# A change to a kernel

A Trainium2 kernel in raw Bass. Each change is traced through the code before it is run; then its result is given, and at the end why.

## The inputs

From the reference program:

~~~python
D_MODEL = 1024
BATCH = 1
SEQ = 256
DEPTH = 2
MEM_LEN = 256
HEAD_DIM = 64
LRU_WIDTH = 256
LRU_BLOCKS = 4
LRU_BLOCK = LRU_WIDTH // LRU_BLOCKS
CONV_WIDTH = 4
LRU_C = 8.0
FOX_HEADS = 8
FOX_WIDTH = FOX_HEADS * HEAD_DIM
RET_HEADS = 4
RET_WIDTH = RET_HEADS * HEAD_DIM
MIX_WIDTH = LRU_WIDTH + FOX_WIDTH + RET_WIDTH
SPLIT_SIZES = (LRU_WIDTH, LRU_WIDTH, FOX_WIDTH, FOX_WIDTH, FOX_WIDTH, FOX_HEADS, RET_WIDTH, RET_WIDTH, RET_WIDTH, RET_WIDTH)
IN_WIDTH = sum(SPLIT_SIZES)
CROSS_HEADS = 4
CROSS_HEAD_DIM = D_MODEL // CROSS_HEADS
D_FF = ((8 * D_MODEL + 3 * 256 - 1) // (3 * 256)) * 256
Q_BLOCK = 128
RET_CHUNK = 128
ROPE_THETA = 10000.0
EPS = 1e-6
NSA_HEADS = 8
NSA_KV_HEADS = 2
CMP_LEN = 32
CMP_STRIDE = 16
CMP_HIDDEN = 256
SLC_LEN = 64
SLC_TOPN = 16
NSA_WINDOW = 512
FORCE_SCORE = 1e4
SB_HEADS = 4
SWA_HEADS = 4
SWA_KV_HEADS = 2
SWA_WINDOW = 128
NUM_BUCKETS = 32
MAX_DISTANCE = 128
N_BIAS_HEADS = NSA_HEADS + SWA_HEADS
D_FF_2 = 2816
NORM_EPS = 1e-6
def setup_inputs(seed=0):
    out = dict(first_inputs(seed))
    for name, value in second_inputs(seed + 1).items():
        if name != "x":
            out[name + "_2"] = value
    return out
def setup_inputs(seed=0):
    import zlib
    import numpy as np
    out = dict(_drawn_inputs(seed))
    spreads = {}
    factors = {'post_mix_g': 2.709,
     'b_rg': 8.0,
     'b_ig': 8.0,
     'pre_cross_g': 3.152,
     'post_cross_g': 2.76,
     'pre_ffn_g': 2.673,
     'post_ffn_g': 3.909,
     'ffn1_norm_2': 8.0,
     'mix_norm_2': 8.0,
     'nsa_q_norm_2': 8.0,
     'nsa_k_norm_2': 8.0,
     'nsa_cmp_k_w1_2': 2.901,
     'nsa_cmp_k_w2_2': 2.865,
     'swa_q_norm_2': 8.0,
     'swa_k_norm_2': 8.0,
     'swa_sinks_2': 42.338,
     'ffn2_norm_2': 8.0}
    for name, (base, spread) in spreads.items():
        noise = np.random.default_rng([zlib.crc32(name.encode()), seed]).standard_normal(out[name].shape)
        drawn = base * np.exp(spread * noise) if base else spread * noise
        out[name] = __import__('jax').numpy.asarray(drawn.astype(out[name].dtype))
    for name, factor in factors.items():
        out[name] = (out[name] * factor).astype(out[name].dtype)
    return out
~~~

## The kernel

This version passes the check below. Parts that the changes do not touch are left out, as marked.

~~~python
import numpy as np
import concourse.bass as bass
from concourse import mybir
F32 = mybir.dt.float32
F32R = mybir.dt.float32r
BF16 = mybir.dt.bfloat16
I32 = mybir.dt.int32
ACT = mybir.ActivationFunctionType
ALU = mybir.AluOpType
AX = mybir.AxisListType
P = 128
D = 1024
KT = D // P
S = 256
ST = S // P
DEPTH = 2
HD = 64
EPS = 1e-6
# ... lines 19 to 45 left out
def columns(**widths):
    at, out = 0, {}
# ... lines 48 to 60 left out
class Signal:
    def __init__(self, nc, name, step=1):
        self.sem, self.step, self.n = nc.alloc_semaphore(name), step, 0
    def at(self, n):
        assert n > 0
        return self.sem, self.step * n
    def next(self):
        self.n += 1
        return self.sem, self.step
    def last(self):
        return self.at(self.n)
def build(nc, A):
    T, AC, V, G, SY = nc.tensor, nc.scalar, nc.vector, nc.gpsimd, nc.sync
# ... lines 74 to 100 left out
    sq = sb("sq", [P, KT, S])
# ... lines 102 to 105 left out
    root, rinv = sb("root", [P, 2, S]), sb("rinv", [P, 2, S])
    scale, scale_col = sb("scale", [P, S]), sb("scale_col", [P, 4])
# ... lines 108 to 113 left out
    avg = sb("avg", [P, P])
# ... lines 115 to 123 left out
    bank = [nc.alloc_psum_tensor(f"bank{i}", [P, 512], F32)[:, :] for i in range(8)]
    two = lambda b: b.rearrange("p (a s) -> p a s", a=2)
    dense = [two(bank[0]), two(bank[1])]
    acc = [two(bank[i]) for i in range(2, 6)]
    misc = [two(bank[6]), two(bank[7])]
    flat = lambda t: t.rearrange("p a s -> p (a s)")
    root_f, rinv_f = flat(root), flat(rinv)
    eps, one = eps_t[:, 0:1], eps_t[:, 1:2]
    scale_2 = scale.unsqueeze(1).broadcast_to([P, 2, S])
    c = lambda name: con[:, CON[name]]
    small_1 = lambda name: small[:, SM1[name]]
# ... lines 135 to 169 left out
    zt, spt = ([t[:, 384 * h:384 * (h + 1)] for h in range(4)] for t in (zts, spts))
    sig = lambda name, step=1: Signal(nc, name, step)
    loaded = [sig(f"loaded{r}", 16) for r in range(RING)]
    hi_done, lo_done, half_used = sig("hi_done"), sig("lo_done"), sig("half_used")
    got_con, got_x, got_mem, got_pos = (sig(n, 16) for n in ("got_con", "got_x", "got_mem", "got_pos"))
    got_small, got_bias, wrote_vec, got_table = (
        sig(n, 16) for n in ("got_small", "got_bias", "wrote_vec", "got_table"))
    skewed = sig("skewed", 16)
    stored = sig("stored", 16)
# ... lines 179 to 187 stand in the diff
    proj_out, rows_out, kv_out, cross_out = (sig(n) for n in ("proj_out", "rows_out", "kv_out", "cross_out"))
    f_read, f_abs, f_exp, f_min, f_ln, c_ready, c_made, c_read = (
        sig(n) for n in ("f_read", "f_abs", "f_exp", "f_min", "f_ln", "c_ready", "c_made", "c_read"))
    conv_made, lru_gated, lam_ln, lam_scaled, decay_made, root_in, gelu_made, lru_made, lru_hi = (
        sig(n) for n in ("conv_made", "lru_gated", "lam_ln", "lam_scaled", "decay_made", "root_in", "gelu_made",
                         "lru_made", "lru_hi"))
    scores_made, scores_read, max_made, exp_made, probs_made, turned, probT_made, probT_made2, values_made = (
        sig(n) for n in ("scores_made", "scores_read", "max_made", "exp_made", "probs_made", "turned",
                         "probT_made", "probT_made2", "values_made"))
    scores_low, scores_high, values_low, values_high = (
        sig(n) for n in ("scores_low", "scores_high", "values_low", "values_high"))
    y_hi_made, y_made = sig("y_hi_made"), sig("y_made")
    scores_side, values_side = (scores_low, scores_high), (values_low, values_high)
    sel_scores_made, win_scores_made, sel_read, win_read, nsa_values_low, nsa_values_high, nsa_hi, nsa_y = (
        sig(n) for n in ("sel_scores_made", "win_scores_made", "sel_read", "win_read",
                         "nsa_values_low", "nsa_values_high", "nsa_hi", "nsa_y"))
    nsa_values_side = (nsa_values_low, nsa_values_high)
    swa_scores_low, swa_scores_high, swa_values_low, swa_values_high, swa_hi, swa_y, sb_values_low, sb_values_high = (
        sig(n) for n in ("swa_scores_low", "swa_scores_high", "swa_values_low", "swa_values_high", "swa_hi", "swa_y",
# ... lines 207 to 210 left out
        sig(n) for n in ("rot_turned", "rot_made", "ret_scores", "ret_decayed", "ret_values", "ret_copied",
                         "ret_mean", "ret_centred", "ret_squared"))
    ret_var, ret_rooted, ret_gate, ret_normed, ret_hi, ret_made = (
        sig(n) for n in ("ret_var", "ret_rooted", "ret_gate", "ret_normed", "ret_hi", "ret_made"))
    wg_ready, mix_out, mix_rows, head_sq, head_mean, head_root, head_normed = (
        sig(n) for n in ("wg_ready", "mix_out", "mix_rows", "head_sq", "head_mean", "head_root", "head_normed"))
    blocks_copied, blocks_made, cmp_hi, cmp_split, cmp_hidden, cmp_turned, cmp_copied, cmp_made, cmp_out = (
        sig(n) for n in ("blocks_copied", "blocks_made", "cmp_hi", "cmp_split", "cmp_hidden", "cmp_turned", "cmp_copied", "cmp_made",
                         "cmp_out"))
    kc_mean, kc_root, kc_normed, gate_made, gate_copied, gate_turned, gate_ready, gates_out = (
        sig(n) for n in ("kc_mean", "kc_root", "kc_normed", "gate_made", "gate_copied", "gate_turned", "gate_ready",
                         "gates_out"))
    mix_read7 = sig("mix_read7")
    sb_scores, sb_abs, sb_ln, sb_strict, sb_sums, sb_less, sb_w, sb_hi, sb_y = (
        sig(n) for n in ("sb_scores", "sb_abs", "sb_ln", "sb_strict", "sb_sums", "sb_less", "sb_w",
                         "sb_hi", "sb_y"))
    branch_gate, branch_read, branch_sum, merged_hi, merged = (
        sig(n) for n in ("branch_gate", "branch_read", "branch_sum", "merged_hi", "merged"))
    def slot_end(name):
        return half_used.at(2 * SLOT_AT[name] + 2)
    def down_end(f, b):
        if b % 2 == 0:
            return down_made.at(2 * f + b // 2 + 1)
        return half_used.at(2 * SLOT_AT[(f, "down", 0)] + FT * (b + 1) // HK)
    def wo_end(block, l, b):
        return half_used.at(2 * SLOT_AT[(block, l, "wo2")] + b + 1)
    def norm_no(L, k, add=False):
        n = 1 + 6 * L + 2 * k + add if L < DEPTH else 1 + 6 * DEPTH + 3 * (L - DEPTH) + k
        return n if n > 1 else 0
    added = [norm_no(L, k, True) for L in range(DEPTH) for k in range(3)]
    by_pairs = [norm_no(L, k) for L in range(DEPTH) for k in (1, 2)] + [norm_no(DEPTH, 0)]
    def sums_before(n):
        return 3 * n - len([a for a in added if a < n]) - 3 * len([a for a in by_pairs if a < n])
    def tensor_program():
# ... lines 245 to 248 left out
        def keep_busy(n, free, out):
            if free:
                T.wait_ge(*free)
            for _ in range(n):
                T.matmul(out[:, 0, :], ones.bitcast(BF16)[:, 0:P], ones.bitcast(BF16), start=True, stop=True)
# ... lines 254 to 262 left out
        def pair_of_squares(n, b):
            T.wait_ge(*squared.at(4 * n + b + 1))
            for k in (2 * b, 2 * b + 1):
                m = T.matmul(misc[0][:, 0, :], avg, sq[:, k, :], start=k == 0, stop=k == KT - 1, skip_group_check=True)
            if b == 3:
                m.then_inc(*mean_made.next())
# ... lines 269 to 304 left out
        def out_by_halves(at, out, parts, ready, then=None):
            for i in range(4):
                if ready[i]:
                    T.wait_ge(*ready[i])
# ... lines 309 to 317 left out
        def mean_square(n, out):
            T.wait_ge(*summed.at(sums_before(n) + 3))
            for k in range(2):
                m = T.matmul(out, avg, sq[:, k, :], start=k == 0, stop=k == 1)
            return m
        def norm_scale(n, by_rows=False):
            if n == 0:
                T.wait_ge(*consts_set.at(5))
            m = mean_square(n, misc[0][:, 0, :])
            if by_rows:
                for rt in range(ST):
                    for k in range(2):
                        m = T.matmul(misc[1][:, 0, rt:rt + 1], sq[:, k, rt * P:(rt + 1) * P], avg[:, 0:1],
                                     start=k == 0, stop=k == 1)
            m.then_inc(*mean_made.next())
        def norm_add(n):
            for b, ready in ((0, summed.at(sums_before(n) + 2)), (3, squared.at(4 * n + 4))):
                T.wait_ge(*ready)
# ... lines 336 to 341 stand in the diff
        def causal_turn(dst, src):
            for to, frm in ((0, S), (1, 0), (2, P)):
                m = T.transpose(dst[:, to * P:(to + 1) * P], src[:, frm:frm + P], c("ident"))
            return m
        def first_weights(name):
            return lo_done.at(2 * SLOT_AT[name] + 1)
        def ffn(f, fed, n, then):
            slot_T((f, "gate", 0), dense[0], xn_hi, xn_lo, fed=fed, squares=n if n in by_pairs else None)
            if n not in by_pairs:
                norm_scale(n)
# ... lines 352 to 370 left out
        for L in range(DEPTH):
# ... lines 372 to 377 left out
            for n, name in enumerate(["fk0", "fk1", "rq", "rk", "rg", "lx", "ly"]):
                T.wait_ge(*proj_out.at(9 * L + n + 1))
                slot_T(at(name), dense[n % 2], xn_hi, xn_lo)
                if L == 0 and n == 0:
                    T.wait_ge(*got_bias.at(3))
                    T.matmul(bank[5][0:12, 0:VEC], tbl34, onehot, start=True, stop=True).then_inc(*vec_made.next())
                    mean_square(1, misc[0][:, 0, :]).then_inc(*mean_made.next())
# ... lines 385 to 495 left out
            def cross_values(h):
# ... lines 497 to 499 left out
                for dt in range(2):
                    for kt in range(2):
                        m = T.matmul(misc[h % 2][:, dt, :], mem_kv[4 + h][:, kt, dt * P:(dt + 1) * P],
                                     fox_probT[h][:, kt * S:(kt + 1) * S], start=kt == 0, stop=kt == 1)
                m.then_inc(*values_made.next())
            for h in range(4):
                cross_scores(h)
            cross_turn(0)
            for h in range(3):
                cross_turn(h + 1)
                cross_values(h)
            cross_values(3)
            T.wait_ge(*y_made.at(8 * L + 6))
# ... lines 513 to 523 stand in the diff
            ffn(DEPTH + 2 * l, 3 * L, norm_no(L, 0), at("nq0"))
            def project(n, form=slot_T, **how):
                if n == 8:
                    T.wait_ge(*mix_out.at(7 * l + 7))
                elif n == 9:
                    T.wait_ge(*mix_rows.at(3 * l + 1))
                else:
                    T.wait_ge(*mix_out.at(7 * l + n - 1))
                form(at(("nq0", "nq1", "nk", "nc", "sq", "sk", "wq", None, "nv", "sv")[n]), dense[n % 2], xn_hi, xn_lo, **how)
            slot_T(at("nq0"), dense[0], xn_hi, xn_lo, fed=3 * L + 1)
            norm_scale(norm_no(L, 1), True)
# ... lines 535 to 599 left out
            T.matmul(misc[0][:, 1, 0:N_CMP], c("blk"), k_root, start=True, stop=True).then_inc(*kc_mean.next())
# ... lines 601 to 650 left out
            def nsa_turn(n):
# ... lines 652 to 661 left out
                T.transpose(bank[6][0:N_CMP, P:S], sel[:, CL], c("ident")).then_inc(*turned.next())
            def nsa_values(p):
# ... lines 664 to 669 left out
                for b in range(2):
                    for kt, cols, frm in ((0, slice(0, S), slice(0, S)), (1, slice(P, S), slice(S, S + P))):
                        for n in (0, 1):
                            v = proj[:, 8, kt, b * P + n * HD:b * P + (n + 1) * HD]
                            T.matmul(bank[7][group_rows(n), cols], v, probT[n][:, b, frm], start=b == kt == 0, stop=False,
                                     skip_group_check=True)
# ... lines 676 to 778 left out
    def scalar_program():
        own = sig("act_own")
        def split_hi(name, parts=(0, 1)):
            for m in [2 * SLOT_AT[name] + part for part in parts]:
# ... lines 783 to 785 left out
                AC.activation(w_hi[m % RING], raw[m % RING], ACT.Copy).then_inc(*hi_done.next())
# ... lines 787 to 791 left out
        def square_pair(src, b):
            AC.activation(sq[:, pair_of(b), :], src, ACT.Square).then_inc(*squared.next())
        def in_pair(i, gain, b):
# ... lines 795 to 798 left out
            AC.activation(xn_hi[:, 2 * b, :], x[:, 2 * b, :], ACT.Copy, scale=gain[:, 2 * b:2 * b + 1])
            AC.activation(xn_hi[:, 2 * b + 1, :], x[:, 2 * b + 1, :], ACT.Copy, scale=gain[:, 2 * b + 1:2 * b + 2]
                          ).then_inc(*in_hi.next())
        def norm_in(i, gain, pairs=range(4)):
            if 0 in pairs:
                load_sqrt()
            for b in pairs:
                in_pair(i, gain, b)
                square_pair(x[:, pair_of(b), :], b)
        def norm_scale(n, by_rows=False):
            AC.wait_ge(*mean_made.at(n + 1))
            i = AC.activation(root[:, 0, :], misc[0][:, 0, :], ACT.Sqrt, bias=eps)
# ... lines 811 to 828 stand in the diff
        def ffn(f, i, gain, n, pairs, beside):
            def silu(j):
                AC.wait_ge(*gate_read.at(FB * f + j + 1))
                AC.activation(act_t, act_t, ACT.Silu).then_inc(*silu_made.next())
            def hidden(j):
                AC.wait_ge(*up_read.at(FB * f + j + 1))
                AC.activation(hid_hi[:, 2 * j:2 * j + 2, :], act_t, ACT.Copy).then_inc(*hid_hi_made.next())
            norm_in(i, gain, pairs)
            ahead((f, "gate", 0))
            norm_scale(n)
# ... lines 839 to 854 left out
        def memory_step(name):
# ... lines 856 to 859 left out
            elif name == "fk1":
                AC.wait_ge(*vec_made.at(1))
                AC.activation(vec_sb, bank[5][0:12, 0:VEC], ACT.Copy, scale=8.0).then_inc(*vec_copied.next())
                AC.wait_ge(*mean_made.at(2))
                AC.activation(root[:, 1, :], misc[0][:, 0, :], ACT.Sqrt, bias=eps).then_inc(*rooted.next())
            elif name in ("rq", "rk", "rg", "lx"):
                b = ("rq", "rk", "rg", "lx").index(name)
                AC.wait_ge(*mem_normed.at(b + 1))
                AC.activation(mem_hi[:, pair_of(b), :], xn[:, pair_of(b), :], ACT.Copy).then_inc(*mem_hi_done.next())
# ... lines 869 to 872 left out
        for L in range(DEPTH):
# ... lines 874 to 876 left out
            if L:
                AC.wait_ge(*small_ready.at(L))
# ... lines 879 to 884 left out
            def out_rows(n, name):
                AC.wait_ge(*slot_end(at(name)))
# ... lines 887 to 891 left out
            AC.activation(f8[:, 1, :], f8[:, 0, :], ACT.Abs, bias=small[0:8, SM1["fox_b"]]).then_inc(*f_abs.next())
            AC.activation(stat[:, 0, 0:2], small_1("lam"), ACT.Abs).then_inc(*own.next())
            AC.wait_ge(*f_abs.last())
            AC.activation(f8[:, 1, :], f8[:, 1, :], ACT.Exp, scale=-1.0).then_inc(*f_exp.next())
            AC.wait_ge(*own.last())
            AC.activation(stat[:, 0, 0:2], stat[:, 0, 0:2], ACT.Exp, scale=-1.0).then_inc(*own.next())
            AC.wait_ge(*f_exp.last())
            AC.activation(f8[:, 1, :], f8[:, 1, :], ACT.Ln, bias=one[0:8]).then_inc(*f_ln.next())
            AC.wait_ge(*own.last())
            AC.activation(stat[:, 0, 0:2], stat[:, 0, 0:2], ACT.Ln, bias=one).then_inc(*lam_ln.next())
# ... lines 902 to 907 left out
            def read_memory_slot(n):
                AC.wait_ge(*slot_end(at(f"ck{n}" if n < 4 else f"cv{n - 4}")))
                AC.activation(mem_kv[n], dense[n % 2], ACT.Copy).then_inc(*kv_out.next())
# ... lines 911 to 932 left out
            AC.activation(y_hi[:, 0:2, :], lru_h, ACT.Copy).then_inc(*lru_hi.next())
# ... lines 934 to 941 left out
            def fox_copy(h):
# ... lines 943 to 945 left out
                AC.activation(fox_probT[h % 4][:, 0:384], fox_bank(h)[:, 0:384], ACT.Copy).then_inc(*probT_made.next())
            def fox_out(p):
                for side in values_side:
                    AC.wait_ge(*side.at(4 * L + p + 1))
                AC.activation(y_hi[:, 2 + p, :], misc[p % 2][:, 0, :], ACT.Copy).then_inc(*y_hi_made.next())
# ... lines 951 to 972 left out
            AC.activation(root_f, bank[7], ACT.Sqrt, bias=eps).then_inc(*ret_rooted.next())
# ... lines 974 to 977 left out
            AC.activation(y_hi[:, 6:8, :], lru_u, ACT.Copy).then_inc(*ret_hi.next())
# ... lines 979 to 988 left out
            def cross_exps(h):
                s4 = fox_stat(h)
                AC.wait_ge(*max_made.at(head + h + 1))
                for rt in range(2):
                    i = AC.activation(fox_logit[h][:, rt * S:(rt + 1) * S], acc[h][:, rt, :], ACT.Exp,
                                      bias=s4[:, 1, rt:rt + 1], scale=0.0625, accum_out=s4[:, 2, rt:rt + 1])
                i.then_inc(*exp_made.next())
            def cross_copy(h):
                AC.wait_ge(*turned.at(head + h + 1))
                AC.activation(fox_probT[h], flat(acc[h]), ACT.Copy).then_inc(*probT_made.next())
            def cross_heads_out(h):
                AC.wait_ge(*values_made.at(4 * L + h + 1))
                AC.activation(y_hi[:, 2 * h:2 * h + 2, :], misc[h % 2], ACT.Copy).then_inc(*y_hi_made.next())
            for h in range(4):
                cross_exps(h)
            cross_copy(0)
            ahead(at("co0"))
            for h in range(3):
                cross_copy(h + 1)
                cross_heads_out(h)
# ... lines 1009 to 1020 stand in the diff
            if l == 0:
                AC.wait_ge(*got_small.at(L + 1))
            def next_in(i, gain, ready=None):
                def pair(b):
                    if b == 0 and ready:
                        AC.wait_ge(*ready)
                    norm_in(i, gain, range(b, b + 1))
                return pair
            if l == 0:
                ffn(DEPTH, 3 * L, next_2("ffn1"), norm_no(L, 0), range(4),
                    next_in(3 * L + 1, small_2("mix"), small_ready.at(L)))
            else:
                ffn(DEPTH + 2 * l, 3 * L, small_2("ffn1"), norm_no(L, 0), range(3, 4), next_in(3 * L + 1, small_2("mix")))
            norm_in(3 * L + 1, small_2("mix"), range(3, 4))
            def squares(n, tiles, ready):
                AC.wait_ge(*ready)
                if n >= 4:
                    AC.wait_ge(*head_mean.at(5 * l + n - 3))
                AC.activation(sq[:, 2 * (n % 4):2 * (n % 4) + tiles.shape[1], :], tiles, ACT.Square).then_inc(*head_sq.next())
            def head_norm(n, w):
# ... lines 1041 to 1043 left out
                AC.activation(root_f[:, 0:w * S], bank[4 + n % 2][:, 0:w * S], ACT.Sqrt, bias=eps).then_inc(*head_root.next())
# ... lines 1045 to 1056 left out
            def cmp_blocks(which):
                AC.wait_ge(*blocks_made.at(2 * l + which + 1))
                AC.activation(cmp_parts[which][0], blocks, ACT.Copy).then_inc(*cmp_hi.next())
            def cmp_hidden_of(which):
                AC.wait_ge(*slot_end(at(("k", "v")[which] + "1")))
# ... lines 1062 to 1066 left out
            def cmp_out_of(which):
                AC.wait_ge(*cmp_made.at(2 * l + which + 1))
                if which:
                    AC.activation(vc, misc[1][0:N_CMP, 0, 0:P], ACT.Copy).then_inc(*cmp_out.next())
                else:
                    AC.activation(kc, misc[0][:, 0, 0:N_CMP], ACT.Copy)
                    AC.activation(k_root, misc[0][:, 0, 0:N_CMP], ACT.Square).then_inc(*cmp_out.next())
            def out_rows(slot, name):
                AC.wait_ge(*slot_end(at(name)))
                for rt in range(ST):
                    i = AC.activation(proj[:, slot, rt, :], dense[slot % 2][:, rt, :], ACT.Copy,
                                      scale=scale_col[:, rt:rt + 1])
                i.then_inc(*mix_rows.next())
            ahead(at("nq0"))
            AC.wait_ge(*slot_end(at("nq0")))
# ... lines 1082 to 1103 left out
            for rt in range(ST):
                i = AC.activation(proj[:, 7, 1, rt * P:(rt + 1) * P], dense[1][:, 1, rt * P:(rt + 1) * P], ACT.Copy,
                                  scale=scale_col[:, rt:rt + 1])
# ... lines 1107 to 1118 left out
            AC.activation(k_root, misc[0][:, 1, 0:N_CMP], ACT.Sqrt, bias=eps).then_inc(*kc_root.next())
            AC.wait_ge(*gate_made.at(l + 1))
            AC.activation(gates_T, bank[5][0:24, 0:S], ACT.Copy).then_inc(*gate_copied.next())
# ... lines 1122 to 1124 left out
            for rt in range(2):
                i = AC.activation(gate24[:, rt, :], bank[5][:, S + rt * 24:S + (rt + 1) * 24], ACT.Sigmoid,
                                  scale=scale_col[:, rt:rt + 1])
            i.then_inc(*gate_ready.next())
            head = 12 * L
            def stick_exp(h):
# ... lines 1131 to 1133 left out
                AC.activation(spt[h], src, ACT.Abs, scale=0.125).then_inc(*sb_abs.next())
                AC.wait_ge(*sb_abs.last())
                AC.activation(spt[h], spt[h], ACT.Exp, scale=-1.0).then_inc(*own.next())
# ... lines 1137 to 1144 left out
            def nsa_copy(h):
# ... lines 1146 to 1151 left out
                AC.activation(probT[h % 2][:, 0, 0:384], bank[4][:, 0:384], ACT.Copy).then_inc(*probT_made.next())
            def nsa_out(p):
                for side in nsa_values_side:
                    AC.wait_ge(*side.at(4 * l + p + 1))
                AC.activation(y_hi[:, p, :], bank[7][:, 0:S], ACT.Copy).then_inc(*nsa_hi.next())
# ... lines 1157 to 1173 left out
            AC.activation(spts, spts, ACT.Ln, bias=one).then_inc(*sb_ln.next())
# ... lines 1175 to 1184 left out
            def swa_copy(h):
# ... lines 1186 to 1188 left out
                AC.activation(probT[0][:, h % 2, 0:384], bank[4][:, 0:384], ACT.Copy).then_inc(*probT_made.next())
            def swa_out(p):
                for side in swa_values_side:
                    AC.wait_ge(*side.at(2 * l + p + 1))
                AC.activation(y_hi[:, 6 + p, :], bank[6][:, 0:S], ACT.Copy).then_inc(*swa_hi.next())
# ... lines 1194 to 1198 left out
            def stick_out(h):
                for side in sb_values_side:
                    AC.wait_ge(*side.at(2 * l + h // 2 + 1))
                AC.activation(y_hi[:, 4 + h // 2, :], bank[7][:, 0:S], ACT.Copy).then_inc(*sb_hi.next())
# ... lines 1203 to 1222 left out
            for b in range(4):
# ... lines 1224 to 1228 left out
                AC.activation(merged_in_hi[:, 2 * b:2 * b + 2, :], sq[:, 0:2, :], ACT.Copy).then_inc(*merged_hi.next())
            beside = next_in(3 * L + 2, small_2("ffn2"))
# ... lines 1231 to 1236 left out
            beside = next_in(3 * (L + 1), small_2("ffn1"), small_ready.at(L + 1)) if l + 1 < DEPTH else lambda b: None
            ffn(DEPTH + 2 * l + 1, 3 * L + 2, small_2("ffn2"), norm_no(L, 2), range(3, 4), beside)
    def vector_program():
        own = sig("dve_own")
        roots = [0]
        def next_root():
            roots[0] += 1
            V.wait_ge(*rooted.at(roots[0]))
# ... lines 1245 to 1252 left out
        def low_half(lo, src, hi, ready, to):
            V.wait_ge(*ready)
            V.tensor_tensor(lo, src, hi.bitcast(F32), ALU.subtract).then_inc(*to.next())
        def add_squares(n, pairs):
            for b in pairs:
                V.wait_ge(*squared.at(4 * n + b + 1))
                if b > 1:
                    V.wait_ge(*summed.at(sums_before(n) + b - 1))
                V.tensor_tensor(sq[:, 0:2, :], sq[:, 0:2, :], sq[:, pair_of(b), :], ALU.add).then_inc(*summed.next())
        def in_pair(i, gain, b):
            V.wait_ge(*in_hi.at(4 * i + b + 1))
            for k in (2 * b, 2 * b + 1):
                m = V.scalar_tensor_tensor(xn_lo[:, k, :], x[:, k, :], gain[:, k:k + 1],
                                           xn_hi[:, k, :].bitcast(F32), ALU.mult, ALU.subtract)
            m.then_inc(*in_lo.next())
        def norm_in(i, gain, update, done=0, beside=None):
            if done:
                in_pair(i, gain, done - 1)
            for b in range(done, 5):
                if b < 4 and update:
                    update(b)
                if b > done:
                    in_pair(i, gain, b - 1)
                if b == 1 and beside:
                    split_lo(beside, (1,))
        def norm_scale(by_rows=False):
            next_root()
            V.reciprocal(scale, root[:, 0, :]).then_inc(*own.next())
# ... lines 1281 to 1304 stand in the diff
            return update
        def ffn(f, i, gain, update, done, beside):
            def silu(j):
                V.wait_ge(*slot_end((f, "gate", j)))
                if j:
                    V.wait_ge(*hid_made.at(FB * f + j))
                V.tensor_tensor(act_t, dense[0], scale_2, ALU.mult).then_inc(*gate_read.next())
            def hidden(j):
                V.wait_ge(*slot_end((f, "up", j)))
                V.wait_ge(*silu_made.at(FB * f + j + 1))
# ... lines 1315 to 1318 left out
            norm_in(i, gain, update, done)
# ... lines 1320 to 1332 left out
        def half_update(f):
            def update(b):
                V.wait_ge(*down_end(f, b))
                V.scalar_tensor_tensor(sq[:, pair_of(b), :], acc[b], 0.5, scale_2, ALU.mult, ALU.mult).then_inc(*own.next())
# ... lines 1337 to 1340 left out
        def new_small(L):
# ... lines 1342 to 1344 left out
            V.tensor_copy(small, small_next).then_inc(*small_ready.next())
            V.wait_ge(*small_ready.last())
# ... lines 1347 to 1351 left out
        def memory_step(b):
            if b == 0:
                next_root()
                V.reciprocal(rinv_f[:, 0:S], root[:, 1, :]).then_inc(*inverted.next())
                V.wait_ge(*got_con.at(1))
                V.wait_ge(*inverted.last())
# ... lines 1358 to 1366 left out
        update = None
        for L in range(DEPTH):
# ... lines 1369 to 1378 left out
            def out_T(n, name):
                V.wait_ge(*slot_end(at(name)))
# ... lines 1381 to 1391 left out
            V.wait_ge(*slot_end(at("f")))
            V.tensor_tensor(f8[:, 0, :], dense[1][0:8, 0, :], scale[0:8, :], ALU.mult).then_inc(*f_read.next())
            V.wait_ge(*f_read.last())
            V.wait_ge(*f_abs.at(L + 1))
            V.tensor_scalar(f8[:, 0, :], f8[:, 0, :], small[0:8, SM1["fox_b"]], 0.0, ALU.add, ALU.min).then_inc(*own.next())
# ... lines 1397 to 1400 left out
            V.tensor_tensor_scan(f8[:, 1, :], ones_row, f8[:, 0, :], 0.0, ALU.mult, ALU.add).then_inc(*own.next())
# ... lines 1402 to 1404 left out
            for h in range(8):
                V.wait_ge(*c_made.at(8 * L + h + 1))
                V.tensor_tensor(c_late[:, h, :], acc[h % 4][:, 0, :], c("causal"), ALU.add)
                V.tensor_tensor(c_early[:, h, :], acc[h % 4][:, 0, 0:P], c("causal")[:, P:S], ALU.add).then_inc(*c_read.next())
# ... lines 1409 to 1411 left out
            V.tensor_scalar(st(1), small_1("lam"), -1.0, 0.0, ALU.mult, ALU.max).then_inc(*own.next())
            V.wait_ge(*own.last())
            V.tensor_tensor(st(1), st(1), st(0), ALU.add).then_inc(*own.next())
# ... lines 1415 to 1435 left out
            V.scalar_tensor_tensor(lru_u, lru_u, 1.0, lru_t, ALU.add, ALU.mult).then_inc(*root_in.next())
# ... lines 1437 to 1449 left out
            def rotary(n):
# ... lines 1451 to 1455 left out
                V.tensor_tensor(other, acc[n], sin.unsqueeze(1).broadcast_to([P, 2, S]), ALU.mult).then_inc(*own.next())
                V.wait_ge(*own.last())
                V.tensor_tensor(dst, dst, other, ALU.add).then_inc(*rot_made.next())
            head = 12 * L
            V.wait_ge(*wrote_vec.at(1))
            def fox_max(h):
# ... lines 1462 to 1466 left out
                V.tensor_tensor_reduce(lg[:, S:S + P], src[:, S:S + P], c_early[:, h, :], 1.0, LOWEST,
                                       ALU.add, ALU.max, s4[:, 0, 1:2]).then_inc(*scores_read.next())
                V.wait_ge(*scores_read.last())
                V.tensor_scalar(s4[:, 1, :], s4[:, 0, :], -0.125, None, ALU.mult).then_inc(*max_made.next())
            def fox_weights(h):
                lg, s4 = fox_logit[h % 4], fox_stat(h)
                V.wait_ge(*exp_made.at(head + h + 1))
                V.reciprocal(s4[:, 3, :], s4[:, 2, :]).then_inc(*own.next())
# ... lines 1475 to 1508 left out
            V.tensor_tensor(lru_u, lru_u, misc[0], ALU.subtract).then_inc(*ret_centred.next())
            V.wait_ge(*ret_rooted.at(L + 1))
            V.reciprocal(rinv_f, root_f).then_inc(*own.next())
            V.wait_ge(*own.last())
            ahead(at("wo0"))
            V.tensor_tensor(lru_u, lru_u, rinv, ALU.mult).then_inc(*own.next())
# ... lines 1515 to 1521 left out
            update = norm_add(norm_no(L, 0, True), small_1("post_mix"), beside=at("cq0"))
            norm_in(3 * L + 1, small_1("pre_cross"), update, beside=at("cq0"))
            for n in range(4):
# ... lines 1525 to 1527 left out
                V.wait_ge(*slot_end(at(f"cq{n}")))
                V.tensor_tensor(proj[:, n, :, :], dense[n % 2], scale_2, ALU.mult).then_inc(*cross_out.next())
            head = 12 * L + 8
            def cross_max(h):
                s4 = fox_stat(h)
                V.wait_ge(*scores_made.at(4 * L + h + 1))
                V.tensor_reduce(s4[:, 0, :], acc[h], AX.X, ALU.max).then_inc(*scores_read.next())
                V.wait_ge(*scores_read.last())
                V.tensor_scalar(s4[:, 1, :], s4[:, 0, :], -0.0625, None, ALU.mult).then_inc(*max_made.next())
            def cross_weights(h):
                s4, lg = fox_stat(h), fox_logit[h]
                V.wait_ge(*exp_made.at(head + h + 1))
                V.reciprocal(s4[:, 3, :], s4[:, 2, :]).then_inc(*own.next())
                V.wait_ge(*own.last())
                for rt in range(2):
                    m = V.tensor_scalar(lg[:, rt * S:(rt + 1) * S], lg[:, rt * S:(rt + 1) * S], s4[:, 3, rt:rt + 1],
                                        None, ALU.mult)
                m.then_inc(*probs_made.next())
            cross_max(0)
            for h in range(3):
                cross_max(h + 1)
                cross_weights(h)
            cross_weights(3)
            ahead(at("co0"))
            for h in range(4):
                low_half(y_lo[:, 2 * h:2 * h + 2, :], misc[h % 2], y_hi[:, 2 * h:2 * h + 2, :],
# ... lines 1554 to 1571 stand in the diff
            at = lambda name: ("b2", l, name)
            def second_small(L):
                new_small(L)
                wg = small_2("w_gate").rearrange("p (k n) -> p k n", k=KT)
                V.tensor_tensor(wg, wg, small_2("mix").unsqueeze(2).broadcast_to([P, KT, 24]), ALU.mult
                                ).then_inc(*wg_ready.next())
            def next_in(i, gain, update):
                def pair(b):
                    if b:
                        in_pair(i, gain, b - 1)
                    update(b)
                return pair
            update = half_update(DEPTH + 2 * l)
            mix_in = next_in(3 * L + 1, small_2("mix"), update)
# ... lines 1586 to 1595 left out
            def out_T(n, name):
                V.wait_ge(*slot_end(at(name)))
                V.tensor_tensor(proj[:, n, :, :], dense[n % 2], scale_2, ALU.mult).then_inc(*mix_out.next())
            def head_norm(n, tiles, gain):
                w = tiles.shape[1]
                V.wait_ge(*head_root.at(5 * l + n + 1))
                V.reciprocal(rinv_f[:, 0:w * S], root_f[:, 0:w * S]).then_inc(*own.next())
                V.wait_ge(*own.last())
                V.scalar_tensor_tensor(tiles, tiles, gain, rinv[:, 0:w, :], ALU.mult, ALU.mult).then_inc(*head_normed.next())
# ... lines 1605 to 1633 left out
            V.wait_ge(*slot_end(at("wkv")))
            V.tensor_tensor(proj[:, 7, 0, :], dense[1][:, 0, :], scale, ALU.mult).then_inc(*mix_read7.next())
# ... lines 1636 to 1641 left out
            V.reciprocal(k_root, k_root).then_inc(*own.next())
# ... lines 1643 to 1645 left out
            def read_gate_slot(n):
                V.wait_ge(*slot_end(at(f"bg{n}")))
# ... lines 1648 to 1675 left out
            def nsa_weights(pos):
# ... lines 1677 to 1679 left out
                V.reciprocal(s6[:, 3, :], s6[:, 2, :]).then_inc(*own.next())
# ... lines 1681 to 1717 left out
            def swa_max(h):
# ... lines 1719 to 1725 left out
                V.tensor_tensor_reduce(lg[:, EARLY_Q], bank[2 + h % 2][:, EARLY_Q], table[:, 8 + of, P:S], 1.0, LOWEST,
                                       ALU.add, ALU.max, s4[:, 0, 1:2]).then_inc(*scores_read.next())
# ... lines 1728 to 1732 left out
            def swa_weights(h):
# ... lines 1734 to 1736 left out
                V.tensor_tensor(s4[:, 3, :], s4[:, 2, :], e2, ALU.add).then_inc(*own.next())
                V.wait_ge(*own.last())
                V.reciprocal(s4[:, 3, :], s4[:, 3, :]).then_inc(*own.next())
                V.wait_ge(*own.last())
                normed_probs(lg, s4)
            def stick_strict(h):
                V.wait_ge(*sb_ln.at(l + 1))
                V.scalar_tensor_tensor(spt[h], zt[h], 0.0, spt[h], ALU.max, ALU.add).then_inc(*own.next())
# ... lines 1745 to 1779 left out
            for b in range(4):
                V.wait_ge(*slot_end(at(f"up{b}")))
# ... lines 1782 to 1790 left out
                V.tensor_tensor(t3[0], t3[0], t3[1], ALU.add).then_inc(*own.next())
                V.wait_ge(*own.last())
                V.tensor_tensor(t3[0], t3[0], t3[2], ALU.add).then_inc(*branch_sum.next())
# ... lines 1794 to 1798 left out
            def add(b):
                V.wait_ge(*wo_end("b2", l, b))
                V.tensor_tensor(x[:, pair_of(b), :], x[:, pair_of(b), :], wo_out[b], ALU.add).then_inc(*x_updated.next())
            beside = next_in(3 * L + 2, small_2("ffn2"), add)
# ... lines 1803 to 1818 left out
    def pool_program():
        own = sig("pool_own")
        def fetch_small(n):
            G.dma_start(small_next if n else small, A["small"][n]).then_inc(*got_small.next())
        def add_squares(n):
            for b in range(1, 4):
                G.wait_ge(*squared.at(4 * n + b + 1))
                if b > 1:
                    G.wait_ge(*summed.at(sums_before(n) + b - 1))
                G.tensor_tensor(sq[:, 0:2, :], sq[:, 0:2, :], sq[:, pair_of(b), :], ALU.add).then_inc(*summed.next())
# ... lines 1829 to 1864 left out
        for L in range(DEPTH):
            for k in range(3):
                if L and k == 0:
                    add_squares(norm_no(L, k))
                if k == 1:
                    G.wait_ge(*slot_end(("b1", L, "co3")))
                    fetch_small(L + 1)
            if L == 0:
                skew = A["skew"].rearrange("(p h v) -> h p v", h=12, v=VEC)
                G.wait_ge(*wrote_vec.at(1))
                for h in range(12):
                    G.wait_ge(*slot_end((L, "up" if h < FB else "down", h % FB)))
                    G.dma_start(skew[h], A["vec"][h:h + 1, :].broadcast_to([P, VEC])).then_inc(*skewed.next())
        G.wait_ge(*skewed.at(12))
        G.wait_ge(*slot_end((DEPTH - 1, "down", FB - 1)))
# ... lines 1880 to 1883 left out
        for L in range(DEPTH, 2 * DEPTH):
            for k in range(3):
                if norm_no(L, k) not in by_pairs:
                    add_squares(norm_no(L, k))
                if k == 1 and L + 1 < 2 * DEPTH:
                    G.wait_ge(*slot_end(("b2", L - DEPTH, "wo3")))
# ... lines 1890 to 1940 left out
def lay_out(a):
# ... lines 1942 to 1948 left out
    at = [0]
# ... lines 1950 to 2002 left out
        (nq, nkc, nvc, nks, nvs, nkw, nvw, ngate, sq, sk, sv, wq, wk, wv, bgate) = np.split(w, np.cumsum(
            [512, 128, 128, 128, 128, 128, 128, 24, 256, 256, 256, 256, 128, 128, 3072])[:-1], axis=1)
# ... lines 2005 to 2039 left out
    bias = np.zeros((34, 12), np.float32)
    bias[0:32] = a["rel_bias_2"]
    bias[32] = BIG / 8
# ... lines 2043 to 2066 left out
~~~

## The check

Each version is built for the chip and then run in the instruction-level simulator with its race detector on. The run must end, and the outputs must be finite and agree with the reference within bounds. A version can fail by a data race, a semaphore race, a deadlock, NaN or inf, wrong values, a read of memory that it has not written, or a refusal by the build. The simulator fills memory that was never written with NaN and refuses most reads of bytes that still belong to an earlier tile.

## Change 1, to the kernel above

~~~diff
--- before.py
+++ after.py
@@ -179,9 +179,9 @@
     consts_set, vec_made, vec_copied, angle_made, trig_made, mem_hi_done, mem_normed, mem_split = (
         sig(n) for n in ("consts_set", "vec_made", "vec_copied", "angle_made", "trig_made", "mem_hi_done",
                          "mem_normed", "mem_split"))
-    small_ready = sig("small_ready")
-    squared, summed, mean_made, eps_added, rooted, inverted = (
-        sig(n) for n in ("squared", "summed", "mean_made", "eps_added", "rooted", "inverted"))
+    small_ready, spread, gained, spread_copied = (sig(n) for n in ("small_ready", "spread", "gained", "spread_copied"))
+    squared, summed, mean_made, eps_made, rooted, inverted = (
+        sig(n) for n in ("squared", "summed", "mean_made", "eps_made", "rooted", "inverted"))
     x_updated, in_hi, in_lo = sig("x_updated"), sig("in_hi"), sig("in_lo")
     gate_read, silu_made, up_read, hid_hi_made, hid_made, down_made = (
         sig(n) for n in ("gate_read", "silu_made", "up_read", "hid_hi_made", "hid_made", "down_made"))
@@ -336,6 +336,30 @@
                 for k in range(2):
                     m = T.matmul(misc[0][:, 0, :], avg, sq[:, 2 * b + k, :], start=b == k == 0, stop=b + k == 4)
             m.then_inc(*mean_made.next())
+        def column_mean(out, tile, first):
+            for rt in range(ST):
+                m = T.matmul(out[:, rt:rt + 1], tile[:, rt * P:(rt + 1) * P], avg[:, 0:1], start=first and rt == 0, stop=True,
+                             skip_group_check=True)
+            return m
+        def norm_add_columns(n, spread_no, eps_tile=None):
+            means = misc[1][:, 0, 0:ST]
+            if eps_tile:
+                T.wait_ge(*eps_made.at(eps_tile))
+                column_mean(means, root[:, 1, :], True)
+            T.wait_ge(*summed.at(sums_before(n) + 2))
+            for k in range(2):
+                column_mean(means, sq[:, k, :], not eps_tile and k == 0)
+            T.wait_ge(*squared.at(4 * n + 4))
+            for k in range(2):
+                m = column_mean(means, sq[:, 6 + k, :], False)
+            m.then_inc(*mean_made.next())
+            keep_busy(5, None, dense[0])
+            T.wait_ge(*inverted.at(spread_no))
+            for out in misc:
+                for rt in range(ST):
+                    m = T.matmul(out[:, 1, rt * P:(rt + 1) * P], scale_col[:, rt:rt + 1].broadcast_to([P, P]), c("ident"),
+                                 start=rt == 0, stop=True, skip_group_check=True)
+                m.then_inc(*spread.next())
         def causal_values(out, v_of, pT, first=True, last=True):
             T.matmul(out, v_of(0), pT[:, 0:S], start=first, stop=False, skip_group_check=True)
             return T.matmul(out[:, P:S], v_of(1), pT[:, S:S + P], start=False, stop=last, skip_group_check=True)
@@ -513,11 +537,11 @@
             for b in range(4):
                 slot_T(at(f"co{b}"), acc[b], y_hi, y_lo, second=None if b else y_made.at(8 * L + 8),
                        ahead=first_weights((L, "gate", 0)) if b == 3 else None)
-            norm_add(norm_no(L, 1, True))
-            keep_busy(50, None, dense[0])
+            norm_add_columns(norm_no(L, 1, True), 3 * L + 3)
+            keep_busy(34, None, dense[0])
             ffn(L, 3 * L + 2, norm_no(L, 2), ("b1", L + 1, "fq0") if L + 1 < DEPTH else (DEPTH, "gate", 0))
-            norm_add(norm_no(L, 2, True))
-            keep_busy(54, None, dense[0])
+            norm_add_columns(norm_no(L, 2, True), 3 * L + 4, L + 1)
+            keep_busy(34, None, dense[0])
         for L in range(DEPTH, 2 * DEPTH):
             l = L - DEPTH
             at = lambda name: ("b2", l, name)
@@ -811,18 +835,22 @@
             if by_rows:
                 i = AC.activation(scale_col[:, 2:4], misc[1][:, 0, 0:2], ACT.Sqrt, bias=eps)
             i.then_inc(*rooted.next())
-        def norm_add(n, ready, scaled=0, beside=None):
+        def norm_add(n, ready, gain=None, floor=eps, beside=None):
             load_sqrt()
             for b in sorted(ready):
                 AC.wait_ge(*ready[b])
                 square_pair(acc[b], b)
             if beside:
                 split_hi(beside, (0,))
-            if scaled:
-                AC.wait_ge(*eps_added.at(scaled))
-                AC.activation(root_f[:, 0:S], root[:, 1, :], ACT.Sqrt, bias=0.0).then_inc(*rooted.next())
+            AC.wait_ge(*mean_made.at(n + 1))
+            if gain is not None:
+                AC.activation(scale_col[:, 2:4], misc[1][:, 0, 0:2], ACT.Sqrt, bias=floor).then_inc(*rooted.next())
+                for k in range(2):
+                    m = AC.activation(sq[:, k, :], acc[0][:, k, :], ACT.Copy, scale=gain[:, k:k + 1])
+                m.then_inc(*gained.next())
+                AC.wait_ge(*spread.at(2 * gained.n))
+                AC.activation(rinv[:, 0, :], misc[1][:, 1, :], ACT.Copy).then_inc(*spread_copied.next())
             else:
-                AC.wait_ge(*mean_made.at(n + 1))
                 AC.activation(root_f[:, 0:S], misc[0][:, 0, :], ACT.Sqrt, bias=eps).then_inc(*rooted.next())
             if beside:
                 split_hi(beside, (1,))
@@ -1009,12 +1037,12 @@
             cross_heads_out(3)
             for b in range(1, 4):
                 ahead(at(f"co{b}"))
-            norm_add(norm_no(L, 1, True), {b: slot_end(at(f"co{b}")) for b in range(4)})
+            norm_add(norm_no(L, 1, True), {b: slot_end(at(f"co{b}")) for b in range(4)}, small_1("post_cross"))
             def squares_of(b):
                 AC.wait_ge(*down_end(L, b))
                 square_pair(acc[b], b)
             ffn(L, 3 * L + 2, small_1("pre_ffn"), norm_no(L, 2), range(4), squares_of)
-            norm_add(norm_no(L, 2, True), {3: down_end(L, 3)}, L + 1)
+            norm_add(norm_no(L, 2, True), {3: down_end(L, 3)}, small_1("post_ffn"), 0.0)
         for L in range(DEPTH, 2 * DEPTH):
             l = L - DEPTH
             at = lambda name: ("b2", l, name)
@@ -1281,24 +1309,31 @@
             if by_rows:
                 V.reciprocal(scale_col[:, 0:2], scale_col[:, 2:4]).then_inc(*own.next())
             V.wait_ge(*own.last())
-        def norm_add(n, gain, scaled=None, beside=None):
-            if not scaled:
+        def norm_add(n, gain, sums=True, columns=0, beside=None):
+            if sums:
                 add_squares(n, range(1, 3))
             if beside:
                 split_lo(beside, (0,))
-            if scaled:
-                V.wait_ge(*scaled)
-                V.wait_ge(*mean_made.at(n + 1))
-                V.tensor_tensor(root[:, 1, :], misc[0][:, 0, :], root[:, 1, :], ALU.add).then_inc(*eps_added.next())
             next_root()
-            V.reciprocal(rinv_f[:, 0:S], root_f[:, 0:S]).then_inc(*inverted.next())
+            if columns:
+                V.reciprocal(scale_col[:, 0:2], scale_col[:, 2:4]).then_inc(*inverted.next())
+            else:
+                V.reciprocal(rinv_f[:, 0:S], root_f[:, 0:S]).then_inc(*inverted.next())
             def update(b):
-                if b == 0:
-                    V.wait_ge(*inverted.last())
-                for k in (2 * b, 2 * b + 1):
-                    m = V.scalar_tensor_tensor(sq[:, k, :], acc[b][:, k % 2, :], gain[:, k:k + 1],
-                                               rinv[:, 0, :], ALU.mult, ALU.mult)
-                m.then_inc(*own.next())
+                if b == 0 and columns:
+                    V.wait_ge(*gained.at(columns))
+                    V.wait_ge(*spread.at(2 * columns - 1))
+                    V.tensor_tensor(sq[:, 0:2, :], sq[:, 0:2, :], misc[0][:, 1, :].unsqueeze(1).broadcast_to([P, 2, S]),
+                                    ALU.mult).then_inc(*own.next())
+                else:
+                    if b == 0:
+                        V.wait_ge(*inverted.last())
+                    if b == 1 and columns:
+                        V.wait_ge(*spread_copied.at(columns))
+                    for k in (2 * b, 2 * b + 1):
+                        m = V.scalar_tensor_tensor(sq[:, k, :], acc[b][:, k % 2, :], gain[:, k:k + 1],
+                                                   rinv[:, 0, :], ALU.mult, ALU.mult)
+                    m.then_inc(*own.next())
                 V.wait_ge(*own.last())
                 V.tensor_tensor(x[:, pair_of(b), :], x[:, pair_of(b), :], sq[:, pair_of(b), :], ALU.add
                                 ).then_inc(*x_updated.next())
@@ -1554,18 +1589,16 @@
                          y_hi_made.at(8 * L + 4 + h + 1), y_made)
             for b in range(1, 4):
                 ahead(at(f"co{b}"))
-            update = norm_add(norm_no(L, 1, True), small_1("post_cross"))
+            update = norm_add(norm_no(L, 1, True), small_1("post_cross"), columns=2 * L + 1)
             n = norm_no(L, 2, True)
-            grown = []
             def squares_of(b):
                 if b == 0:
-                    V.scalar_tensor_tensor(root[:, 1, :], root[:, 0, :], EPS, root[:, 0, :], ALU.mult, ALU.mult
-                                           ).then_inc(*own.next())
-                    grown.append(own.last())
+                    V.scalar_tensor_tensor(root[:, 1, :], root[:, 0, :], EPS * KT, root[:, 0, :], ALU.mult, ALU.mult
+                                           ).then_inc(*eps_made.next())
                 else:
                     add_squares(n, range(b, b + 1))
             ffn(L, 3 * L + 2, small_1("pre_ffn"), update, 0, squares_of)
-            update = norm_add(n, small_1("post_ffn"), grown[0])
+            update = norm_add(n, small_1("post_ffn"), False, 2 * L + 2)
         last = update
         for L in range(DEPTH, 2 * DEPTH):
             l = L - DEPTH
~~~

### Trace

1. The diff, hunk by hunk.
 - Signals: adds `spread`, `gained`, `spread_copied`; `eps_added` becomes `eps_made`.
 - Tensor: adds `column_mean` and `norm_add_columns`, touching `misc[1][:, 0, 0:2]` (bank 7), `misc[0][:, 1, :]` and `misc[1][:, 1, :]` (banks 6 and 7, columns 256 to 511), `dense[0]` and `scale_col`.
 - Tensor calls: `3*L+3` for post_cross, `3*L+4` with eps tile `L+1` for post_ffn; keep_busy counts change.
 - Scalar `norm_add`: root of two columns into `scale_col[:, 2:4]`, gain copies into `sq[:, 0:2]`, copy of the spread into `rinv[:, 0, :]`.
 - Scalar calls: pass gains, and floor 0.0 for post_ffn.
 - Vector `norm_add` and `update`: column reciprocal and a new form for pair 0.
 - Vector calls: eps tile `EPS * KT`, columns `2*L+1` and `2*L+2`.

2. Does `inverted.at(spread_no)` count the right events? Vector increments `inverted` once in `memory_step(0)` and once per `norm_add`. Layer 0: memory 1, post_mix 2, post_cross 3, post_ffn 4. Layer 1: 5, 6, 7. The formulas give 3, 4 and 6, 7. The counts agree.

3. Do the other counters agree? `spread` rises by 2 per use: totals 2, 4, 6, 8. Vector waits for `2*columns-1` with columns 1, 2, 3, 4, so 1, 3, 5, 7, which is the misc[0] half. Scalar waits for `2 * gained.n`, evaluated after `gained.next()`, so 2, 4, 6, 8. `eps_made` is 1 then 2, matching `L+1`, and `if eps_tile` is true for both. `rooted` still gets one increment per Scalar `norm_add` against one `next_root()`. `mean_made` still gets one per Tensor call. Each of these counters has one incrementing engine, so no other engine's increment can satisfy a wait.

4. Is the mean right? `column_mean` puts `tile[:, rt*P:(rt+1)*P]` stationary and `avg[:, 0:1]` moving, so partition p of column rt receives the mean for token rt*128+p. The form is that of the by-rows code. For post_cross the start flag is set at k = 0, rt = 0 only. By the Trainium skill's page on PSUM, that clears the bank's written bits, so rt = 1 overwrites and later matmuls add. The accumulated tiles are sq 0 and 1 (pairs 0 to 2 folded after `summed` +2) and sq 6 and 7 (after `squared` 4n+4), which is all four pairs. For post_ffn the eps tile opens the group and `not eps_tile and k == 0` is False, so nothing clears it again.

5. Is eps scaled properly? The eps tile holds `EPS*8*root^2` in every partition; 128 partitions times 1/1024 give 1/8, so the result is `EPS*root^2`. The old code added exactly that directly to the mean. Floor 0.0 is then correct, and the old code already passed `bias=0.0` to the same function.

6. Does the spread matmul do what is meant? `scale_col[:, rt:rt+1].broadcast_to([P, P])` stationary with `c("ident")` moving gives out[m, n] = scale_col[n, rt], the per-token value on every partition. rt = 0 clears the bank's bits and writes columns 256 to 383; rt = 1 overwrites 384 to 511. Clearing does not touch data. A zero-step stationary operand is new here; the skill's partition rule concerns dim 0, which remains the ordinary 128 rows, and nothing printed forbids step 0 along the free dimension. The declarations of `scale_col`, `sq`, `root` and `avg` take the same default type; the type of `con` lies in left-out lines.

7. Who last used banks 6 and 7? For post_cross, cross values in `misc` are read by Scalar into `y_hi` and by Vector in `low_half`; Tensor waits `y_made.at(8*L+8)` before the second half of co0, so those reads have ended. For post_ffn, the previous user of bank 7 is Scalar's `rinv` copy. Vector waits `spread_copied` in update(1), well before the eps tile, and Tensor waits `eps_made`. Bank 6's mean was read by Scalar before Vector's `norm_scale`, also before the eps write. Closed.

8. Can Tensor overwrite the means or spread while they are read? After the mean it writes only `dense[0]`, then waits on `inverted`, which follows Scalar's root. After the spread, keep_busy uses bank 0. The next bank-6 write, `pair_of_squares(n, 0)`, waits on Scalar's square of the updated x; that update follows Vector's read of `misc[0][:, 1, :]`. At layer turn the printed `norm_scale` waits on three sums, later still. During the spread, Vector may read bank 6 while Tensor writes bank 7; these are different banks.

9. sq[:, 0:2]: does Scalar's gain copy collide? It follows `mean_made`, so Tensor's reads and Vector's folding adds are finished. Vector's in-place multiply waits for `gained` and `spread`. It has one PSUM input and one SBUF input, which is legal. Scalar's next write of pair 0, squaring the new x, needs the updated pair; the wait inside `in_pair` is among left-out lines and unchanged.

10. Is `rinv[:, 0, :]` safe now that Scalar writes it? Earlier Vector readers in the post_mix updates end with `V.wait_ge(*own.last())`, and Vector's later `inverted` increment leads to `spread`, on which Scalar waits. Readers b = 1, 2, 3 come after the `spread_copied` wait at b = 1. Pair 0 does not read it. Ordered both ways.

11. `scale_col`: Scalar's second write to columns 2 and 3 follows the first spread, hence Vector's read. Vector's second write to columns 0 and 1 follows Tensor's earlier reads through the `spread` wait. Block 2's by-rows use is later still.

12. `root`: `root[:, 0, :]` is written by Scalar's `norm_scale` and read by Vector for eps; its next write follows Tensor's eps-dependent mean. `root[:, 1, :]` is read by Tensor before `mean_made`; it is overwritten far later. No collision.

13. `small`: Scalar now reads post_ffn's gain directly. The reload in `new_small` is by Vector, which reads that same gain itself in updates 1 to 3, after update(0) waited on `gained`. `acc[0]` is likewise read only until `gained`; rewriting it needs inputs that Scalar produces afterwards.

14. Deadlock? The chain is squares, Vector sums, Tensor mean, Scalar root, Vector reciprocal, Tensor spread, Scalar copy, Vector update(1). No engine waits for something behind itself: Scalar's gain copies need only `mean_made`, and Tensor's keep_busy(5) waits on nothing. The eps write runs inside Vector's ffn via `squares_of(0)`, before Tensor's wait can matter.

15. Forecast: no fault found. The riskiest new access is Vector's read of `misc[0][:, 1, :]` beside Tensor's later bank-6 writes; `V.wait_ge(*spread.at(2 * columns - 1))` orders it in front, and `squared.at(4 * n + b + 1)` behind. Residual doubt rests on the zero-step stationary operand and left-out lines.

Verdict before the run: it passes the check (chance of passing: 85 in 100).

### Result

The version passed the check. It also gave the right result on a Trainium2 chip.

## Why change 1 passed

A near version failed with a data race:

~~~text
PsumBankConflict: PSUM bank conflict (core 0): Activation READ(bank7) and the earlier DVE READ(bank7) both use PSUM bank 7, partitions 0-31, and nothing orders them: the earlier instruction is DVE instruction #284 and engine Activation is only synchronized with DVE instructions through #283.
Prior Instruction I-23508 : DVE TensorTensor wait:S[spread]>=1 out=[dt.float32@sq_set:[[2048, 128], [1, 512]]] in=[dt.float32@sq_set:[[2048, 128], [1, 512]], dt.float32@bank7_set+256:[[512, 128], [0, 2], [1, 256]]] op=AluOpType.mult  update:S[dve_own]++1
[cut]
~~~

From that version to this one:

~~~diff
--- before.py
+++ after.py
@@ -356,8 +356,9 @@
             keep_busy(5, None, dense[0])
             T.wait_ge(*inverted.at(spread_no))
-            for rt in range(ST):
-                m = T.matmul(misc[1][:, 1, rt * P:(rt + 1) * P], scale_col[:, rt:rt + 1].broadcast_to([P, P]), c("ident"),
-                             start=rt == 0, stop=True, skip_group_check=True)
-            m.then_inc(*spread.next())
+            for out in misc:
+                for rt in range(ST):
+                    m = T.matmul(out[:, 1, rt * P:(rt + 1) * P], scale_col[:, rt:rt + 1].broadcast_to([P, P]), c("ident"),
+                                 start=rt == 0, stop=True, skip_group_check=True)
+                m.then_inc(*spread.next())
         def causal_values(out, v_of, pT, first=True, last=True):
             T.matmul(out, v_of(0), pT[:, 0:S], start=first, stop=False, skip_group_check=True)
@@ -848,5 +849,5 @@
                     m = AC.activation(sq[:, k, :], acc[0][:, k, :], ACT.Copy, scale=gain[:, k:k + 1])
                 m.then_inc(*gained.next())
-                AC.wait_ge(*spread.at(gained.n))
+                AC.wait_ge(*spread.at(2 * gained.n))
                 AC.activation(rinv[:, 0, :], misc[1][:, 1, :], ACT.Copy).then_inc(*spread_copied.next())
             else:
@@ -1322,6 +1323,6 @@
                 if b == 0 and columns:
                     V.wait_ge(*gained.at(columns))
-                    V.wait_ge(*spread.at(columns))
-                    V.tensor_tensor(sq[:, 0:2, :], sq[:, 0:2, :], misc[1][:, 1, :].unsqueeze(1).broadcast_to([P, 2, S]),
+                    V.wait_ge(*spread.at(2 * columns - 1))
+                    V.tensor_tensor(sq[:, 0:2, :], sq[:, 0:2, :], misc[0][:, 1, :].unsqueeze(1).broadcast_to([P, 2, S]),
                                     ALU.mult).then_inc(*own.next())
                 else:
~~~

The place where it could most easily break is the moment after the spread, when Scalar copies the spread into `rinv[:, 0, :]` and Vector multiplies pair 0 by it. Nothing orders these two reads against each other: each waits on `spread`, and neither waits for the other.

The near version spread into `misc[1]` alone, so both read bank 7. Its message names a DVE TensorTensor reading `bank7_set+256` after `wait:S[spread]>=1` and an Activation READ of bank7 on partitions 0-31. The Activation instruction is not printed. Activation is ordered behind DVE only through #283, the instruction before that multiply, which fits `AC.activation(rinv[:, 0, :], misc[1][:, 1, :], ACT.Copy)`: it reads bank 7 after waiting on `spread`, which follows Vector's reciprocal.

Here `for out in misc` writes the value to banks 6 and 7. Vector reads `misc[0][:, 1, :]` after `spread.at(2 * columns - 1)`, Scalar reads `misc[1][:, 1, :]` after `spread.at(2 * gained.n)`. Vector may start while Tensor still fills bank 7, but it touches only bank 6.

The deciding rule is in the Trainium skill's page on PSUM: two engines may not access one bank and quadrant at once, and a ScalarE read with a VectorE read raises the error too. The message agrees. The near version on a chip is not run.

The trace in hindsight. The forecast was right. Steps 3 and 8 came nearest to the deciding point: Vector's wait is met by "the misc[0] half", and Vector reads bank 6 while bank 7 is written. The trace never set Scalar's read of the spread against Vector's read, the pair that failed in the near version; step 15 weighed Vector's read only against Tensor's bank-6 writes. Step 6's doubt over the zero-step stationary operand and the type of `con` is settled by the pass and the chip run. Step 9 rested on left-out lines of `in_pair`. Step 11's conclusion holds, but Vector's own `spread` wait covers only the bank-6 matmuls' reads of `scale_col`; the bank-7 matmuls' reads are covered by Scalar's wait on `2 * gained.n`, which reaches Vector through `spread_copied`.

To carry over. When a change lets Scalar and Vector both take a value from PSUM with no wait between them, check that they read different banks or quadrants, since on trn2 two reads of one bank and quadrant also collide.
